# Two-layer conformer trunk with feed-forward, convolution and differential-attention blocks

A Trainium2 kernel in Tile, and a series of changes to it. Each change is traced through the code, then its result is given.

The kernel keeps 544 tokens of 1024 features in eight SBUF tiles `x[k]` and runs two layers over them, with feed-forward blocks around a convolution in the first and around differential attention in the second. Weight chunks stream through `wraw` on the sync queue, ScalarE and VectorE split each into a high and a low part, and TensorE sums three products per tile in PSUM. In the convolution the `D_T` tiles run 31 depthwise taps as elementwise work, the first two issued at once and the rest queued for `pop` to issue between projections, while the `P_T` tiles run them as matmuls in `pconv` with weights from the `wt` tag. The body stands inside `tc.manual_schedule()`, so each engine issues in the order written, and Tile adds the semaphores and hands out slots per tag.

## The inputs

The reference program's inputs, by name, type and shape:

~~~text
x_prompt: float32 [1, 512, 1024]
x_sample: float32 [1, 32, 1024]
cache_k: float32 [1, 1, 128, 16, 64]
cache_v: float32 [1, 1, 128, 8, 128]
state_conv: float32 [1, 1, 30, 1024]
ffn1_norm: float32 [2, 1024]
ffn1_w_gate: float32 [2, 1024, 2816]
ffn1_w_up: float32 [2, 1024, 2816]
ffn1_w_down: float32 [2, 2816, 1024]
mix_norm: float32 [2, 1024]
ffn2_norm: float32 [2, 1024]
ffn2_w_gate: float32 [2, 1024, 2816]
ffn2_w_up: float32 [2, 1024, 2816]
ffn2_w_down: float32 [2, 2816, 1024]
conv_w_pw1: float32 [1, 1024, 2048]
conv_b_pw1: float32 [1, 2048]
conv_w_dw: float32 [1, 31, 1024]
conv_b_dw: float32 [1, 1024]
conv_ln_g: float32 [1, 1024]
conv_ln_b: float32 [1, 1024]
conv_w_pw2: float32 [1, 1024, 1024]
conv_b_pw2: float32 [1, 1024]
attn_w_qkv: float32 [1, 1024, 3072]
attn_lambda_q1: float32 [1, 64]
attn_lambda_k1: float32 [1, 64]
attn_lambda_q2: float32 [1, 64]
attn_lambda_k2: float32 [1, 64]
attn_subln: float32 [1, 128]
attn_w_o: float32 [1, 1024, 1024]
final_norm: float32 [1024]
~~~

## The kernel

This version passes the check below.

~~~python
import math
from contextlib import ExitStack
import concourse.bass as bass
import concourse.tile as tile
from concourse import mybir
from concourse._compat import with_exitstack
from concourse.masks import make_identity
F32 = mybir.dt.float32
F32R = mybir.dt.float32r
AF = mybir.ActivationFunctionType
ALU = mybir.AluOpType
AX = mybir.AxisListType
P = 128
NPR = 512
NSM = 32
T = NPR + NSM
HT = T // 2
DM = 1024
KD = DM // P
DFF = 2816
KF = DFF // P
NH = 8
PAST = 128
CW = 31
ST = CW - 1
UE = ST + NPR + ST + NSM
EPS = 1e-6
LI = 0.8 - 0.6 * math.exp(-0.3)
BIG = -float(2.0 ** 100)
DCH = (8, 7, 7)
V_F1 = 0
V_MIX = 16
V_F2 = 32
V_FIN = 48
V_BPW1 = 56
V_BDW = 72
V_LNG = 80
V_LNB = 88
V_BPW2 = 96
V_SUB = 104
V_LAM = 105
V_DW = 109
V_BDX = V_DW + KD * CW
V_N = V_BDX + 4 * KD
SCHED = {
    False: dict(s=((3, 6, 10), (7, 10, 14), (12, 16, 20), (18, 22, 27)), vt=13, pv=31, sm=(5, 8, 12, 17),
                n=((22, 24), (34, 36)), f=(0, 0, 0), w=(4, 4, 4)),
    True: dict(s=((3, 5, 8), (6, 9, 12), (10, 13, 16), (14, 17, 20)), vt=10, pv=22, sm=(5, 7, 9, 13),
               n=((16, 18), (23, 24)), f=(0, 0, 0), w=(4, 4, 4)),
}
D_T = (0, 1, 2, 3)
P_T = (4, 5, 6, 7)
NU = (NPR + 2 * 32) // 4
NX = NU + 8
NJ = 9
@with_exitstack
def trunk_kernel(ctx, tc, xT, ckT, cv, stT, stP, wtp, vec, gu0, dn0, pw1, pw2, gu1, dn1,
                 gu2, dn2, qkv, wo, gu3, dn3, yT, kT, vT, cpT, csT):
    nc = tc.nc
    const = ctx.enter_context(tc.tile_pool(name="const", bufs=1))
    xp = ctx.enter_context(tc.tile_pool(name="xp", bufs=1))
    wraw = ctx.enter_context(tc.tile_pool(name="wraw", bufs=3))
    wsp = ctx.enter_context(tc.tile_pool(name="wsp", bufs=3))
    tp = ctx.enter_context(tc.tile_pool(name="tp", bufs=2))
    def f32(t):
        return t.bitcast(F32)
    def halves(t):
        return t.rearrange("p (a n) -> p a n", a=2)
    vecs = const.tile([P, V_N], F32, name="vecs")
    ident = const.tile([P, P], F32, name="ident")
    ones_d = const.tile([P, P], F32, name="ones_d")
    ones_e = const.tile([P, P], F32, name="ones_e")
    one_1 = const.tile([64, P], F32, name="one_1")
    eps_t = const.tile([P, 1], F32, name="eps_t")
    ones_m = const.tile([P, P], F32, name="ones_m")
    sel = const.tile([P, 64], F32, name="sel")
    neglam = const.tile([P, 1], F32, name="neglam")
    lamcol = const.tile([P, 1], F32, name="lamcol")
    subc = const.tile([P, 1], F32, name="subc")
    lprod = const.tile([64, 2], F32, name="lprod")
    lexp = const.tile([P, 2], F32, name="lexp")
    x = [xp.tile([P, T], F32, name=f"x{k}") for k in range(KD)]
    def vcol(c):
        return vecs[:, c:c + 1]
    chunks = []
    def add_rows(ap):
        for m in range(ap.shape[0]):
            chunks.append((ap[m], ap.shape[2]))
    def add_down(ap):
        for o in range(KD):
            c = 0
            for n in DCH:
                chunks.append((ap[o, :, c * P:(c + n) * P], n * P))
                c += n
    for g, d, mid in ((gu0, dn0, (pw1, pw2)), (gu1, dn1, ()), (gu2, dn2, (qkv, wo)), (gu3, dn3, ())):
        add_rows(g)
        add_down(d)
        for w in mid:
            add_rows(w)
    WMAX = 1024
    RAWB, LOOK = 3, 2
    raw_t, spl_t = {}, {}
    pos = {"load": 0, "split": 0, "get": 0}
    def w_load():
        i = pos["load"]
        if i >= len(chunks):
            return
        ap, n = chunks[i]
        t = wraw.tile([P, WMAX], F32, tag="wr", name="wr")
        nc.sync.dma_start(out=t[:, :n], in_=ap)
        raw_t[i] = t
        pos["load"] += 1
    def w_split():
        i = pos["split"]
        if i >= len(chunks):
            return
        n = chunks[i][1]
        r = raw_t.pop(i)
        hi = wsp.tile([P, WMAX], F32R, tag="whi", name="whi")
        lo = wsp.tile([P, WMAX], F32R, tag="wlo", name="wlo")
        nc.scalar.activation(out=hi[:, :n], in_=r[:, :n], func=AF.Copy)
        nc.vector.tensor_tensor(out=lo[:, :n], in0=r[:, :n], in1=f32(hi[:, :n]), op=ALU.subtract)
        spl_t[i] = (hi, lo)
        pos["split"] += 1
        w_load()
    def w_ahead(i):
        while pos["split"] <= min(i, len(chunks) - 1):
            w_split()
    def w_get(look=LOOK):
        i = pos["get"]
        pos["get"] += 1
        w_ahead(i + look)
        return spl_t.pop(i)
    def mm3(ps, w, c, xh, xl, first, last):
        hi, lo = w
        a = c * P
        wh, wl = hi[:, a:a + P], lo[:, a:a + P]
        for s in range(2):
            nc.tensor.matmul(out=ps[:, s, :HT], lhsT=wh, rhs=xh[:, s * HT:(s + 1) * HT],
                             start=first, stop=False)
        for s in range(2):
            nc.tensor.matmul(out=ps[:, s, :HT], lhsT=wh, rhs=xl[:, s * HT:(s + 1) * HT],
                             start=False, stop=False)
        for s in range(2):
            nc.tensor.matmul(out=ps[:, s, :HT], lhsT=wl, rhs=xh[:, s * HT:(s + 1) * HT],
                             start=False, stop=last)
    def pv(ps):
        return ps[:, :, :HT]
    xh, xl = {}, {}
    nst = {}
    def norm_tile(k, gc, split=True, sq=True):
        if split:
            h = xp.tile([P, T], F32R, tag=f"xh{k}", name=f"xh{k}")
            l = xp.tile([P, T], F32R, tag=f"xl{k}", name=f"xl{k}")
            nc.scalar.activation(out=h, in_=x[k], func=AF.Copy, scale=vcol(gc + k))
            nc.vector.scalar_tensor_tensor(out=l, in0=x[k], scalar=vcol(gc + k), in1=f32(h),
                                           op0=ALU.mult, op1=ALU.subtract)
            xh[k], xl[k] = h, l
        if sq:
            norm_sq(k)
    def norm_sq(k):
        if k == 0:
            nst["acc"] = tp.tile([P, T], F32, tag="acc", name="acc", bufs=1)
            nc.scalar.activation(out=nst["acc"], in_=x[k], func=AF.Square)
        else:
            sq = tp.tile([P, T], F32, tag="sq", name="sq", bufs=1)
            nc.scalar.activation(out=sq, in_=x[k], func=AF.Square)
            nc.vector.tensor_tensor(out=nst["acc"], in0=nst["acc"], in1=sq, op=ALU.add)
    def bcast_sum(ps, lhs, src, n=T):
        if n == T:
            for s in range(2):
                nc.tensor.matmul(out=ps[:, s, :HT], lhsT=lhs, rhs=src[:, s * HT:(s + 1) * HT],
                                 start=True, stop=True)
        else:
            nc.tensor.matmul(out=ps, lhsT=lhs, rhs=src, start=True, stop=True)
    def norm_fin(ps, table=AF.Silu):
        bcast_sum(ps, ones_d, nst["acc"])
        r = tp.tile([P, T], F32, tag="r", name="r", bufs=1)
        nc.scalar.activation(out=halves(r), in_=pv(ps), func=AF.Sqrt, bias=eps_t)
        if table is not None:
            nc.scalar.preload_act_table(table)
        nc.vector.reciprocal(out=r, in_=r)
        nst["r"] = r
    def split(src, h, l):
        nc.scalar.activation(out=h, in_=src, func=AF.Copy)
        nc.vector.tensor_tensor(out=l, in0=src, in1=f32(h), op=ALU.subtract)
    def proj(ps, w, last=None):
        for k in range(KD):
            mm3(ps, w, k, xh[k], xl[k], k == 0, k == KD - 1)
    def ffn(alloc, done, first=False):
        with tc.tile_pool(name="hp", bufs=1) as hp:
            hh, hl = [], []
            for m in range(KF):
                pg = alloc()
                w = w_get()
                if m == 0 and first:
                    for k in range(KD):
                        norm_sq(k)
                proj(pg, w)
                if m == 0 and not first:
                    norm_fin(alloc())
                pu = alloc()
                w = w_get()
                proj(pu, w)
                if m == 0 and first:
                    norm_fin(alloc())
                r = halves(nst["r"])
                g = tp.tile([P, T], F32, tag="g", name="g")
                u = tp.tile([P, T], F32, tag="u", name="u")
                nc.vector.tensor_tensor(out=halves(g), in0=pv(pg), in1=r, op=ALU.mult)
                nc.scalar.activation(out=g, in_=g, func=AF.Silu)
                nc.vector.tensor_tensor(out=halves(u), in0=pv(pu), in1=r, op=ALU.mult)
                nc.vector.tensor_tensor(out=g, in0=g, in1=u, op=ALU.mult)
                h = hp.tile([P, T], F32R, name=f"hh{m}")
                l = hp.tile([P, T], F32R, name=f"hl{m}")
                split(g, h, l)
                hh.append(h)
                hl.append(l)
            for o in range(KD):
                ps = alloc()
                k = 0
                for n in DCH:
                    w = w_get()
                    for c in range(n):
                        mm3(ps, w, c, hh[k], hl[k], k == 0, k == KF - 1)
                        k += 1
                nc.vector.scalar_tensor_tensor(out=halves(x[o]), in0=pv(ps), scalar=0.5, in1=halves(x[o]),
                                               op0=ALU.mult, op1=ALU.add)
                done(o)
    def conv(alloc, next_gc):
        with tc.tile_pool(name="cp", bufs=1) as cp, \
             tc.tile_pool(name="dp", bufs=1, space=bass.MemoryType.DRAM) as dp:
            conv_body(alloc, next_gc, cp, dp)
    def conv_body(alloc, next_gc, cp, dp):
        NO = UE - ST
        taps = []
        u_t, c_t, x_t = {}, {}, {}
        wt = {}
        wtn = [0]
        def ct(tag, shape, dt=F32, bufs=1):
            return cp.tile(shape, dt, tag=tag, name=tag, bufs=bufs)
        def wt_load():
            i = wtn[0]
            if i < 4 * len(P_T):
                t = ct("wt", [P, NJ * P], bufs=4)
                nc.sync.dma_start(out=t, in_=wtp[i])
                wt[i] = t
                wtn[0] += 1
        def pop(n):
            for _ in range(min(n, len(taps))):
                taps.pop(0)()
        def queue_taps(j):
            e = u_t[j]
            acc = []
            def tap(t):
                if t == 0:
                    acc.extend((ct(f"c{j}", [P, NO]), ct(f"d{j}", [P, NO])))
                    c_t[j] = acc[0]
                a = acc[t % 2]
                wcol = vcol(V_DW + j * CW + t)
                if t == 0:
                    nc.scalar.activation(out=a, in_=e[:, t:t + NO], func=AF.Identity, scale=wcol, bias=vcol(V_BDW + j))
                elif t == 1:
                    nc.scalar.activation(out=a, in_=e[:, t:t + NO], func=AF.Copy, scale=wcol)
                else:
                    nc.vector.scalar_tensor_tensor(out=a, in0=e[:, t:t + NO], scalar=wcol, in1=a,
                                                   op0=ALU.mult, op1=ALU.add)
            tap(0)
            tap(1)
            for t in range(2, CW):
                taps.append(lambda t=t: tap(t))
            taps.append(lambda: nc.vector.tensor_tensor(out=acc[0], in0=acc[0], in1=acc[1], op=ALU.add))
        def segs(j, dst):
            c = c_t[j]
            if j in D_T:
                return [(dst[:, 0:NPR], c[:, 0:NPR]), (dst[:, NPR:T], c[:, NPR + ST:NO])]
            out = []
            for d0, d1, n0, n1 in ((0, NPR, 0, 128), (NPR, T, 136, 144)):
                out.append((dst[:, d0:d1].rearrange("q (n p) -> q n p", p=4),
                            c[:, :, n0:n1].rearrange("q p n -> q n p")))
            return out
        def pw1_pair(j, first):
            pg = alloc()
            proj(pg, w_get())
            if first:
                norm_fin(alloc(), AF.Sigmoid)
            r = halves(nst["r"])
            a = tp.tile([P, T], F32, tag="u", name="a")
            g = tp.tile([P, T], F32, tag="g", name="g")
            nc.vector.tensor_tensor(out=halves(g), in0=pv(pg), in1=r, op=ALU.mult)
            nc.scalar.activation(out=g, in_=g, func=AF.Sigmoid, bias=vcol(V_BPW1 + KD + j))
            pop(5)
            pa = alloc()
            proj(pa, w_get())
            nc.vector.tensor_tensor(out=halves(a), in0=pv(pa), in1=r, op=ALU.mult)
            if j in D_T:
                e = ct(f"u{j}", [P, UE])
                nc.gpsimd.memset(e[:, 0:ST], 0.0)
                nc.gpsimd.dma_start(out=e[:, ST + NPR:2 * ST + NPR], in_=stT[:, j, :])
                for d0, s0, n in ((ST, 0, NPR), (2 * ST + NPR, NPR, NSM)):
                    nc.vector.scalar_tensor_tensor(out=e[:, d0:d0 + n], in0=a[:, s0:s0 + n],
                                                   scalar=vcol(V_BPW1 + j), in1=g[:, s0:s0 + n],
                                                   op0=ALU.add, op1=ALU.mult)
                nc.gpsimd.dma_start(out=cpT[:, j, :], in_=e[:, NPR:NPR + ST])
                nc.gpsimd.dma_start(out=csT[:, j, :], in_=e[:, UE - ST:UE])
                u_t[j] = e
                queue_taps(j)
            else:
                e = ct(f"u{j}", [P, 4, NU])
                nc.gpsimd.dma_start(out=e[:, :, 128:136], in_=stP[:, j])
                for d0, s0, n in ((0, 0, 128), (136, NPR, 8)):
                    nc.vector.scalar_tensor_tensor(out=e[:, :, d0:d0 + n].rearrange("q s n -> q n s"),
                                                   in0=a[:, s0:s0 + 4 * n].rearrange("q (n s) -> q n s", s=4),
                                                   scalar=vcol(V_BPW1 + j),
                                                   in1=g[:, s0:s0 + 4 * n].rearrange("q (n s) -> q n s", s=4),
                                                   op0=ALU.add, op1=ALU.mult)
                d = dp.tile([4, 4, 32, NU], F32, tag="du", name="du", bufs=2)
                for q in range(4):
                    nc.sync.dma_start(out=d[q].rearrange("s c n -> c s n"), in_=e[32 * q:32 * q + 32])
                xt = ct("X", [P, 4, NX], bufs=3)
                nc.gpsimd.memset(xt[:, :, 0:8], 0.0)
                nc.sync.dma_start(out=xt[:, :, 8:NX], in_=d.rearrange("g s c n -> (s c) g n"))
                x_t[j] = xt
                cs = ct("cs", [P, 64], bufs=2)
                for z, n0 in ((0, 120), (32, 136)):
                    nc.gpsimd.tensor_copy(out=cs[:, z:z + 32].rearrange("q (n s) -> q n s", s=4),
                                          in_=e[:, :, n0:n0 + 8].rearrange("q s n -> q n s"))
                nc.gpsimd.dma_start(out=cpT[:, j, :], in_=cs[:, 2:32])
                nc.gpsimd.dma_start(out=csT[:, j, :], in_=cs[:, 34:64])
            pop(5)
        def pconv(j):
            ps = alloc()
            xt = x_t.pop(j)
            cv_sb = ct("cvP", [P, 4, NU], bufs=2)
            b = 4 * P_T.index(j)
            for q in range(4):
                o = ps[:, q % 2, (q // 2) * 256:(q // 2) * 256 + NU]
                w = wt.pop(b + q)
                for t in range(NJ):
                    nc.tensor.matmul(out=o, lhsT=w[:, t * P:(t + 1) * P], rhs=xt[:, q, t:t + NU],
                                     start=t == 0, stop=t == NJ - 1)
                wt_load()
            for q in range(4):
                o = ps[:, q % 2, (q // 2) * 256:(q // 2) * 256 + NU]
                nc.scalar.activation(out=cv_sb[:, q, :], in_=o, func=AF.Identity, bias=vcol(V_BDX + 4 * j + q))
            d = dp.tile([4, 4, 32, NU], F32, tag="dc", name="dc", bufs=2)
            nc.sync.dma_start(out=d.rearrange("g p c n -> (p c) g n"), in_=cv_sb)
            c = ct(f"c{j}", [P, 4, NU])
            for q in range(4):
                nc.sync.dma_start(out=c[32 * q:32 * q + 32], in_=d[q].rearrange("p c n -> c p n"))
            c_t[j] = c
        dtl = {}
        mu = ct("mu", [P, T])
        sde = ct("sde", [P, T])
        sqe = ct("sqe", [P, T])
        def center(j, eng):
            t = ct(f"d{j}", [P, T])
            for (o, i_), (m, _) in zip(segs(j, t), segs(j, mu)):
                eng.tensor_tensor(out=o, in0=i_, in1=m, op=ALU.subtract)
            dtl[j] = t
        def square(j, accum):
            t = dtl[j]
            q = ct("sqc", [P, T], bufs=2)
            nc.scalar.activation(out=q, in_=t, func=AF.Square)
            if accum == 0:
                nc.gpsimd.tensor_copy(out=sde, in_=t)
                nc.gpsimd.tensor_copy(out=sqe, in_=q)
            elif accum == 1:
                nc.gpsimd.tensor_tensor(out=sde, in0=sde, in1=t, op=ALU.add)
                nc.gpsimd.tensor_tensor(out=sqe, in0=sqe, in1=q, op=ALU.add)
            return q
        def acc_mm(ps, src, first, last):
            for s in range(2):
                nc.tensor.matmul(out=ps[:, s, :HT], lhsT=ones_d, rhs=src[:, s * HT:(s + 1) * HT],
                                 start=first, stop=last)
        for _ in range(4):
            wt_load()
        csum = ct("csum", [P, T])
        for j in range(KD):
            pw1_pair(j, j == 0)
            if j == P_T[2]:
                pconv(P_T[0])
                pop(10)
        while len(taps) > 2 * (CW - 1):
            pop(1)
        for n, j in enumerate(D_T[:2]):
            for o, i_ in segs(j, csum):
                if n == 0:
                    nc.gpsimd.tensor_copy(out=o, in_=i_)
                else:
                    nc.gpsimd.tensor_tensor(out=o, in0=o, in1=i_, op=ALU.add)
        pconv(P_T[1])
        pop(12)
        pm = alloc()
        for s in range(2):
            nc.tensor.matmul(out=pm[:, s, :HT], lhsT=ones_m, rhs=csum[:, s * HT:(s + 1) * HT], start=True, stop=True)
        nc.scalar.activation(out=halves(mu), in_=pv(pm), func=AF.Copy)
        center(D_T[0], nc.gpsimd)
        center(D_T[1], nc.gpsimd)
        center(P_T[0], nc.gpsimd)
        while len(taps) > CW - 1:
            pop(1)
        pconv(P_T[2])
        square(D_T[0], 0)
        square(D_T[1], 1)
        center(D_T[2], nc.gpsimd)
        center(P_T[1], nc.gpsimd)
        pop(12)
        pconv(P_T[3])
        square(P_T[0], 1)
        square(D_T[2], 1)
        square(P_T[1], 1)
        pop(len(taps))
        late = (P_T[2], D_T[3], P_T[3])
        pd = alloc()
        pq = alloc()
        for n, j in enumerate(late):
            center(j, nc.vector)
            q = square(j, 2)
            if n == 1:
                acc_mm(pd, sde, False, False)
                acc_mm(pq, sqe, False, False)
            acc_mm(pd, dtl[j], n == 0, n == len(late) - 1)
            acc_mm(pq, q, n == 0, n == len(late) - 1)
        d2 = ct("csum", [P, T])
        rs = ct("mu", [P, T])
        nb = ct("sde", [P, T])
        nc.scalar.activation(out=halves(d2), in_=pv(pd), func=AF.Square)
        nc.scalar.preload_act_table(AF.Sqrt)
        nc.vector.tensor_tensor(out=halves(rs), in0=pv(pq), in1=halves(d2), op=ALU.subtract)
        nc.scalar.activation(out=rs, in_=rs, func=AF.Sqrt, bias=eps_t)
        nc.scalar.preload_act_table(AF.Silu)
        nc.vector.reciprocal(out=rs, in_=rs)
        nc.vector.scalar_tensor_tensor(out=halves(nb), in0=pv(pd), scalar=-1.0, in1=halves(rs),
                                       op0=ALU.mult, op1=ALU.mult)
        yh, yl = [], []
        def y_lo(j):
            l = ct(f"c{j}", [P, T], F32R)
            nc.vector.tensor_tensor(out=l, in0=dtl[j], in1=f32(yh[j]), op=ALU.subtract)
            yl.append(l)
        for j in range(KD):
            t = dtl[j]
            nc.vector.tensor_tensor(out=t, in0=t, in1=rs, op=ALU.mult)
            nc.vector.tensor_tensor(out=t, in0=t, in1=nb, op=ALU.add)
            if j:
                y_lo(j - 1)
            nc.scalar.activation(out=t, in_=t, func=AF.Silu, scale=vcol(V_LNG + j), bias=vcol(V_LNB + j))
            h = ct(f"u{j}", [P, T], F32R)
            nc.scalar.activation(out=h, in_=t, func=AF.Copy)
            yh.append(h)
        y_lo(KD - 1)
        pss = [alloc() for _ in range(4)]
        for k in range(KD):
            if k % 2 == 0:
                w = w_get()
            for q in range(4):
                mm3(pss[q], w, (k % 2) * 4 + q, yh[k], yl[k], k == 0, k == KD - 1)
        def fin(o, ps):
            nc.vector.scalar_tensor_tensor(out=halves(x[o]), in0=pv(ps), scalar=vcol(V_BPW2 + o),
                                           in1=halves(x[o]), op0=ALU.add, op1=ALU.add)
        for o in range(4):
            fin(o, pss[o])
        for o in range(4):
            norm_tile(o, next_gc)
        for o in range(4, KD):
            ps = alloc()
            w = w_get()
            for k in range(KD):
                mm3(ps, w, k, yh[k], yl[k], k == 0, k == KD - 1)
            fin(o, ps)
            norm_tile(o, next_gc)
    def attn(mm, at, done):
        with tc.tile_pool(name="ap", bufs=1) as ap:
            attn_body(mm, at, done, ap)
    def attn_body(mm, at, done, ap):
        sc = 0.125
        st = {}
        oh, ol = {}, {}
        def A(tag, shape, dt=F32, bufs=1):
            return ap.tile(shape, dt, tag=tag, name=tag, bufs=bufs)
        pl = at()
        nc.vector.tensor_tensor(out=lprod[:, 0:1], in0=vecs[0:64, V_LAM:V_LAM + 1],
                                in1=vecs[0:64, V_LAM + 1:V_LAM + 2], op=ALU.mult)
        nc.vector.tensor_tensor(out=lprod[:, 1:2], in0=vecs[0:64, V_LAM + 2:V_LAM + 3],
                                in1=vecs[0:64, V_LAM + 3:V_LAM + 4], op=ALU.mult)
        nc.tensor.matmul(out=pl[:, 0:2], lhsT=one_1, rhs=lprod, start=True, stop=True)
        nc.scalar.activation(out=lexp, in_=pl[:, 0:2], func=AF.Exp)
        nc.vector.scalar_tensor_tensor(out=neglam, in0=lexp[:, 1:2], scalar=-LI, in1=lexp[:, 0:1],
                                       op0=ALU.add, op1=ALU.subtract)
        nc.vector.memset(lamcol, 1.0)
        for p0 in (32, 96):
            nc.vector.tensor_copy(out=lamcol[p0:p0 + 32, :], in_=neglam[p0:p0 + 32, :])
        nc.vector.tensor_scalar(out=subc, in0=vcol(V_SUB), scalar1=1.0 - LI, scalar2=None, op0=ALU.mult)
        ck = A("ck", [P, NH * PAST])
        cvt = A("cv", [P, NH * P])
        nc.gpsimd.dma_start(out=ck, in_=ckT)
        nc.gpsimd.dma_start(out=cvt, in_=cv)
        def fin_q(h):
            ps = st.pop(("m", h, 0))
            qf = tp.tile([P, T], F32, tag="g", name="qf")
            nc.vector.tensor_tensor(out=halves(qf), in0=pv(ps), in1=halves(nst["r"]), op=ALU.mult)
            qh, ql = A("qh", [P, NPR], F32R, 2), A("ql", [P, NPR], F32R, 2)
            split(qf[:, :NPR], qh, ql)
            qz = A("qz", [P, 64], F32, 2)
            nc.gpsimd.memset(qz, 0.0)
            nc.gpsimd.tensor_copy(out=qz[0:64, 0:32], in_=qf[0:64, NPR:T])
            nc.gpsimd.tensor_copy(out=qz[64:128, 32:64], in_=qf[64:128, NPR:T])
            st[h] = {"qh": qh, "ql": ql, "qz": qz}
        def fin_k(h):
            ps = st.pop(("m", h, 1))
            kf = tp.tile([P, T], F32, tag="u", name="kf")
            nc.vector.tensor_tensor(out=halves(kf), in0=pv(ps), in1=halves(nst["r"]), op=ALU.mult)
            nc.gpsimd.dma_start(out=kT[:, h, :], in_=kf)
            kh, kl = A("kh", [P, NPR], F32R, 2), A("kl", [P, NPR], F32R, 2)
            split(kf[:, :NPR], kh, kl)
            ks = A("ks", [P, NSM], F32, 2)
            nc.gpsimd.tensor_copy(out=ks, in_=kf[:, NPR:T])
            st[h].update(ks=ks, kh=kh, kl=kl)
        def fin_v(h):
            ps = st.pop(("m", h, 2))
            vf = tp.tile([P, T], F32, tag="g", name="vf")
            nc.vector.tensor_tensor(out=halves(vf), in0=pv(ps), in1=halves(nst["r"]), op=ALU.mult)
            nc.gpsimd.dma_start(out=vT[:, h, :], in_=vf)
            st[h]["vf"] = vf
        def vtrans(h):
            d = st[h]
            p = at()
            for i in range(4):
                nc.tensor.transpose(p[:, i * P:(i + 1) * P], d["vf"][:, i * P:(i + 1) * P], ident)
            vh, vl = A("vh", [P, NPR], F32R, 2), A("vl", [P, NPR], F32R, 2)
            split(p, vh, vl)
            p2 = at()
            nc.tensor.transpose(p2[0:NSM, 0:P], d["vf"][:, NPR:T], ident)
            vs = A("vs", [P, P], F32, 2)
            nc.scalar.activation(out=vs[0:NSM, :], in_=p2[0:NSM, 0:P], func=AF.Copy)
            d.update(vh=vh, vl=vl, vs=vs)
        def small(tag):
            return tp.tile([P, 2], F32, tag=tag, name=tag, bufs=3)
        def sm_a(srcs, n, e):
            m = len(srcs)
            mx, nm, sm = small("mx"), small("nm"), small("sm")
            for c, p in enumerate(srcs):
                nc.vector.reduce_max(out=mx[:, c:c + 1], in_=p, axis=AX.X)
            nc.vector.tensor_scalar(out=nm[:, :m], in0=mx[:, :m], scalar1=-sc, scalar2=None, op0=ALU.mult)
            for c, p in enumerate(srcs):
                nc.scalar.activation(out=e[c][:, :n], in_=p, func=AF.Exp, scale=sc,
                                     bias=nm[:, c:c + 1], accum_out=sm[:, c:c + 1])
            return sm
        def s_a(h, i):
            d = st[h]
            n = P * (i + 1)
            p = [at(), at()]
            for c in range(2):
                pr = slice(c * 64, c * 64 + 64)
                qs = slice(i * P, i * P + P)
                for z, (a, b) in enumerate((("qh", "kh"), ("qh", "kl"), ("ql", "kh"))):
                    nc.tensor.matmul(out=p[c][:, :n], lhsT=d[a][pr, qs], rhs=d[b][pr, :n],
                                     start=z == 0, stop=z == 2)
                nc.vector.memset(p[c][0:64, n - 64:n], BIG)
            e = [A(f"e{c}", [P, 512], F32, 2) for c in range(2)]
            sm = sm_a([p[0][:, :n], p[1][:, :n]], n, e)
            d["s", i] = (e, sm)
        def s_b(h, i):
            d = st[h]
            n = P * (i + 1)
            e, sm = d.pop(("s", i))
            cf = small("cf")
            nc.vector.reciprocal(out=cf, in_=sm)
            nc.vector.tensor_tensor(out=cf[:, 1:2], in0=cf[:, 1:2], in1=neglam, op=ALU.mult)
            nc.scalar.activation(out=e[1][:, :n], in_=e[1][:, :n], func=AF.Copy, scale=cf[:, 1:2])
            nc.vector.scalar_tensor_tensor(out=e[0][:, :n], in0=e[0][:, :n], scalar=cf[:, 0:1], in1=e[1][:, :n],
                                           op0=ALU.mult, op1=ALU.add)
            d["a", i] = e[0]
        def atr(h, i):
            d = st[h]
            a = d.pop(("a", i))
            n = i + 1
            p = at()
            for kb in range(n):
                nc.tensor.transpose(p[:, kb * P:(kb + 1) * P], a[:, kb * P:(kb + 1) * P], ident)
            if i == 0:
                d["aT"] = [A(f"aT{z}", [P, 4 * 416], F32R) for z in range(2)]
            src = p[:, :n * P].rearrange("q (b n) -> q b n", n=P)
            th, tl = [t.rearrange("q (x n) -> q x n", n=P)[:, i:i + 3 * i + 1:3, :] if i else
                      t.rearrange("q (x n) -> q x n", n=P)[:, 0:1, :] for t in d["aT"]]
            nc.scalar.activation(out=th, in_=src, func=AF.Copy)
            nc.vector.tensor_tensor(out=tl, in0=src, in1=f32(th), op=ALU.subtract)
        def pvs(h):
            d = st[h]
            p = at()
            th, tl = d["aT"]
            for kb in range(4):
                q = slice(kb * P, NPR)
                ks = slice(kb * P, (kb + 1) * P)
                aq = slice(kb * 512, kb * 384 + NPR)
                for z, (a, b) in enumerate(((d["vh"], th), (d["vh"], tl), (d["vl"], th))):
                    nc.tensor.matmul(out=p[:, q], lhsT=a[:, ks], rhs=b[:, aq],
                                     start=(kb == 0 and z == 0), stop=(kb == 3 and z == 2))
            if "of" not in d:
                d["of"] = A("of", [P, T], F32, 3)
            nc.scalar.activation(out=d["of"][:, :NPR], in_=p, func=AF.Copy)
        def ss_a(j):
            p = at()
            for a in range(2):
                d = st[2 * j + a]
                rows = slice(64 * a, 64 * a + 64)
                nc.tensor.matmul(out=p[rows, 0:PAST], lhsT=d["qz"], rhs=ck[:, (2 * j + a) * PAST:(2 * j + a + 1) * PAST],
                                 start=True, stop=True)
                nc.tensor.matmul(out=p[rows, PAST:PAST + NSM], lhsT=d["qz"], rhs=d["ks"],
                                 start=True, stop=True)
            n = PAST + NSM
            e = A("es", [P, n])
            st["s"] = (e, sm_a([p[:, :n]], n, [e]))
        def ss_b(j):
            e, sm = st.pop("s")
            cf = small("cf")
            nc.vector.reciprocal(out=cf[:, 0:1], in_=sm[:, 0:1])
            nc.vector.tensor_tensor(out=cf[:, 0:1], in0=cf[:, 0:1], in1=lamcol, op=ALU.mult)
            nc.vector.tensor_scalar(out=e, in0=e, scalar1=cf[:, 0:1], scalar2=None, op0=ALU.mult)
            st["e"] = e
        def st_(j):
            e = st.pop("e")
            p = at()
            nc.tensor.matmul(out=p[:, 0:64], lhsT=e[:, 0:PAST], rhs=sel, start=True, stop=True)
            nc.tensor.matmul(out=p[0:NSM, 64:128], lhsT=e[:, PAST:PAST + NSM], rhs=sel, start=True, stop=True)
            aT = A("aTs", [P, 128])
            nc.vector.tensor_copy(out=aT[:, 0:64], in_=p[:, 0:64])
            nc.vector.tensor_copy(out=aT[0:NSM, 64:128], in_=p[0:NSM, 64:128])
            st["aTs"] = aT
        def sv_(j):
            aT = st.pop("aTs")
            p = at()
            for a in range(2):
                h = 2 * j + a
                o = p[:, a * NSM:(a + 1) * NSM]
                nc.tensor.matmul(out=o, lhsT=cvt[:, h * P:(h + 1) * P],
                                 rhs=aT[:, 32 * a:32 * a + 32], start=True, stop=False)
                nc.tensor.matmul(out=o, lhsT=st[h]["vs"][0:NSM, :],
                                 rhs=aT[0:NSM, 64 + 32 * a:96 + 32 * a], start=False, stop=True)
            for a in range(2):
                d = st[2 * j + a]
                if "of" not in d:
                    d["of"] = A("of", [P, T], F32, 3)
                nc.vector.tensor_copy(out=d["of"][:, NPR:T], in_=p[:, a * NSM:(a + 1) * NSM])
        def hn_a(h):
            d = st[h]
            of = d["of"]
            sq = tp.tile([P, T], F32, tag="acc", name="sqo", bufs=1)
            nc.scalar.activation(out=sq, in_=of, func=AF.Square)
            y = tp.tile([P, T], F32, tag="sq", name="rv", bufs=1)
            z = A("rz", [P, T])
            for c in range(2):
                p = at()
                nc.tensor.matmul(out=p[:, :HT], lhsT=ones_e, rhs=sq[:, c * HT:(c + 1) * HT], start=True, stop=True)
                nc.scalar.activation(out=z[:, c * HT:(c + 1) * HT], in_=p[:, :HT], func=AF.Identity, bias=eps_t)
            nc.scalar.activation(out=y, in_=z, func=AF.Ln)
            nc.scalar.activation(out=y, in_=y, func=AF.Exp, scale=-0.5)
            nc.vector.scalar_tensor_tensor(out=z, in0=z, scalar=-0.5, in1=y, op0=ALU.mult, op1=ALU.mult)
            d["n"] = (y, z)
        def hn_b(h):
            d = st.pop(h)
            of = d["of"]
            y, z = d["n"]
            nc.vector.tensor_tensor(out=z, in0=z, in1=y, op=ALU.mult)
            nc.vector.scalar_tensor_tensor(out=y, in0=z, scalar=1.5, in1=y, op0=ALU.add, op1=ALU.mult)
            nc.vector.scalar_tensor_tensor(out=of, in0=of, scalar=subc, in1=y, op0=ALU.mult, op1=ALU.mult)
            oh[h], ol[h] = A(f"oh{h}", [P, T], F32R), A(f"ol{h}", [P, T], F32R)
            split(of, oh[h], ol[h])
        ev = []
        def at_step(t, f, *a):
            ev.append((t, len(ev), f, a))
        w0 = pos["get"]
        for h in range(NH):
            b = 24 * h + 16
            c = SCHED[h == NH - 1]
            for i, ts in enumerate(c["s"]):
                for t, f in zip(ts, (s_a, s_b, atr)):
                    at_step(b + t, f, h, i)
            at_step(b + c["vt"], vtrans, h)
            at_step(b + c["pv"], pvs, h)
            if h % 2:
                for t, f in zip(c["sm"], (ss_a, ss_b, st_, sv_)):
                    at_step(b + t, f, h // 2)
                for g, ts in enumerate(c["n"]):
                    for t, f in zip(ts, (hn_a, hn_b)):
                        at_step(b + t, f, h - 1 + g)
            for i, f in enumerate((fin_q, fin_k, fin_v)):
                at_step(24 * h + 8 * i + 8 + c["f"][i], f, h)
                at_step(24 * h + 8 * i + c["w"][i], w_ahead, w0 + 3 * h + i + LOOK)
        ev.sort(key=lambda e: (e[0], e[1]))
        now = [0]
        def run_due(lim):
            while ev and ev[0][0] <= lim:
                _, _, f, a = ev.pop(0)
                f(*a)
        def step():
            now[0] += 1
            run_due(now[0])
        for h in range(NH):
            for t in range(3):
                ps = mm()
                st["m", h, t] = ps
                w = w_get(0)
                for k in range(KD):
                    mm3(ps, w, k, xh[k], xl[k], k == 0, k == KD - 1)
                    if k == KD - 1:
                        if h == 0 and t == 0:
                            norm_fin(mm(), None)
                            nc.scalar.preload_act_table_set("natural_log_exp_and_others")
                    step()
        ps2 = [mm(), mm()]
        w2 = [w_get(), w_get(1)]
        for kr in (range(NH - 2), range(NH - 2, NH - 1), range(NH - 1, NH)):
            if kr[0] == NH - 1:
                run_due(10 ** 6)
            for o in range(2):
                for k in kr:
                    while k not in oh:
                        step()
                    mm3(ps2[o], w2[o], k, oh[k], ol[k], k == 0, k == NH - 1)
                    step()
        for o in range(KD):
            if o < 2:
                ps = ps2[o]
            else:
                ps = mm()
                w = w_get()
                for k in range(NH):
                    mm3(ps, w, k, oh[k], ol[k], k == 0, k == NH - 1)
            nc.vector.tensor_tensor(out=halves(x[o]), in0=pv(ps), in1=halves(x[o]), op=ALU.add)
            done(o)
    def final(al):
        def done(o):
            sq = tp.tile([P, T], F32, tag="sq", name="sq", bufs=1)
            if o == 0:
                nst["acc"] = tp.tile([P, T], F32, tag="acc", name="acc", bufs=1)
                nc.scalar.activation(out=nst["acc"], in_=x[o], func=AF.Square)
            else:
                nc.scalar.activation(out=sq, in_=x[o], func=AF.Square)
                if o < KD - 1:
                    nc.vector.tensor_tensor(out=nst["acc"], in0=nst["acc"], in1=sq, op=ALU.add)
            nst["last"] = sq
            nc.scalar.activation(out=x[o], in_=x[o], func=AF.Copy, scale=vcol(V_FIN + o))
        ffn(al, done)
        with tc.tile_pool(name="yp", bufs=1) as yp:
            ps = al()
            for s, src in ((0, nst["acc"]), (1, nst["last"])):
                for z in range(2):
                    nc.tensor.matmul(out=ps[:, z, :HT], lhsT=ones_d, rhs=src[:, z * HT:(z + 1) * HT],
                                     start=s == 0, stop=s == 1)
            r = tp.tile([P, T], F32, tag="r", name="r", bufs=1)
            nc.scalar.activation(out=halves(r), in_=pv(ps), func=AF.Sqrt, bias=eps_t)
            nc.vector.reciprocal(out=r, in_=r)
            for k in range(KD):
                e = nc.gpsimd if k in (2, 5) else nc.vector
                t = yp.tile([P, T], F32, name=f"y{k}")
                e.tensor_tensor(out=t, in0=x[k], in1=r, op=ALU.mult)
                (nc.sync if k % 2 else nc.scalar).dma_start(out=yT[:, k, :], in_=t)
    with tc.manual_schedule():
        nc.scalar.preload_act_table(AF.Silu)
        nc.sync.dma_start(out=vecs, in_=vec)
        for k in range(KD):
            nc.sync.dma_start(out=x[k], in_=xT[:, k, :])
            if k == 0:
                w_load()
        for _ in range(RAWB - 1):
            w_load()
        make_identity(nc, ident)
        nc.vector.memset(ones_d, 1.0 / DM)
        nc.vector.memset(ones_e, 1.0 / P)
        nc.vector.memset(one_1, 1.0)
        nc.vector.memset(eps_t, EPS)
        nc.vector.memset(ones_m, 1.0 / (2 * P))
        nc.vector.memset(sel, 0.0)
        for a in range(2):
            for c in range(2):
                p0 = 64 * a + 32 * c
                nc.vector.tensor_copy(out=sel[p0:p0 + 32, 32 * a:32 * a + 32], in_=ident[p0:p0 + 32, p0:p0 + 32])
        for k in range(KD):
            norm_tile(k, V_F1, sq=False)
            if k == 0:
                w_split()
        def psum(n, shape, pool, tag, bufs):
            def f():
                return pool.tile(shape, F32, tag=tag, name=tag, bufs=bufs)
            return f
        with tc.tile_pool(name="psa", bufs=4, space=bass.MemoryType.PSUM) as pp:
            al = psum(4, [P, 2, 512], pp, "a", 4)
            ffn(al, lambda o: norm_tile(o, V_MIX), True)
            conv(al, V_F2)
            ffn(al, lambda o: norm_tile(o, V_F1 + KD))
            ffn(al, lambda o: norm_tile(o, V_MIX + KD))
        with tc.tile_pool(name="psb", bufs=2, space=bass.MemoryType.PSUM) as pp:
            attn(psum(2, [P, 2, 512], pp, "m", 2), psum(4, [P, 512], pp, "t", 4), lambda o: norm_tile(o, V_F2 + KD))
        with tc.tile_pool(name="psc", bufs=4, space=bass.MemoryType.PSUM) as pp:
            al = psum(4, [P, 2, 512], pp, "c", 4)
            final(al)
def _stripes(w, order=None):
    import numpy as np
    k, m = w.shape
    a = w.reshape(k // P, P, m // P, P).transpose(2, 1, 0, 3).reshape(m // P, P, (k // P) * P)
    return a if order is None else a[np.asarray(order)]
def kernel(**inputs):
    import numpy as np
    import concourse.bacc as bacc
    from concourse.bass_utils import run_bass_kernel_spmd
    I = {n: np.asarray(v) for n, v in inputs.items()}
    def cols(v):
        return np.asarray(v).reshape(-1, P).T
    def feat(a):
        return np.asarray(a).reshape(a.shape[0], KD, P).transpose(2, 1, 0)
    pad = [np.concatenate([I[n][0], np.zeros(64, I[n].dtype)])[:, None]
           for n in ("attn_lambda_q1", "attn_lambda_k1", "attn_lambda_q2", "attn_lambda_k2")]
    dw = I["conv_w_dw"][0].T.reshape(KD, P, CW).transpose(1, 0, 2).reshape(P, KD * CW)
    bd = I["conv_b_dw"][0].reshape(KD, 4, 1, 32)
    bdx = np.broadcast_to(bd, (KD, 4, 4, 32)).transpose(2, 3, 0, 1).reshape(P, KD * 4)
    stp = np.concatenate([np.zeros((2, DM), np.float32), I["state_conv"][0, 0]], axis=0)
    stp = stp.reshape(8, 4, KD, P).transpose(3, 2, 1, 0)
    wd = I["conv_w_dw"][0].reshape(CW, KD, 4, 32)
    wtp = np.zeros((len(P_T), 4, P, NJ * P), np.float32)
    ar = np.arange(32)
    for n, t in enumerate(P_T):
        for j in range(NJ):
            for a in range(4):
                for b in range(4):
                    k = 4 * j + a - b - 2
                    if 0 <= k < CW:
                        for q in range(4):
                            wtp[n, q, a * 32 + ar, j * P + b * 32 + ar] = wd[k, t, q]
    wtp = wtp.reshape(4 * len(P_T), P, NJ * P)
    vec = np.concatenate([cols(I["ffn1_norm"]), cols(I["mix_norm"]), cols(I["ffn2_norm"]),
                          cols(I["final_norm"]), cols(I["conv_b_pw1"]), cols(I["conv_b_dw"]),
                          cols(I["conv_ln_g"]), cols(I["conv_ln_b"]), cols(I["conv_b_pw2"]),
                          cols(I["attn_subln"])] + pad + [dw, bdx], axis=1)
    x = np.concatenate([I["x_prompt"][0], I["x_sample"][0]], axis=0)
    pair = [i for j in range(KD) for i in (j + KD, j)]
    trip = [i for j in range(NH) for i in (j, j + NH, j + 2 * NH)]
    def gate_up(n, i):
        g, u = _stripes(I[n + "_w_gate"][i]), _stripes(I[n + "_w_up"][i])
        return np.stack([g, u], axis=1).reshape(2 * KF, P, DM)
    w2 = I["conv_w_pw2"][0]
    pw2 = np.concatenate([w2[:, :512].reshape(4, 2, P, 512).transpose(0, 2, 1, 3).reshape(4, P, DM),
                          _stripes(w2[:, 512:])])
    arr = {
        "xT": feat(x),
        "ckT": I["cache_k"][0, 0].reshape(PAST, NH, P).transpose(2, 1, 0).reshape(P, NH * PAST),
        "cv": I["cache_v"][0, 0].reshape(PAST, NH * P),
        "stT": feat(I["state_conv"][0, 0]),
        "stP": stp, "wtp": wtp,
        "vec": vec,
        "gu0": gate_up("ffn1", 0), "dn0": _stripes(I["ffn1_w_down"][0]),
        "pw1": _stripes(I["conv_w_pw1"][0], pair), "pw2": pw2,
        "gu1": gate_up("ffn2", 0), "dn1": _stripes(I["ffn2_w_down"][0]),
        "gu2": gate_up("ffn1", 1), "dn2": _stripes(I["ffn1_w_down"][1]),
        "qkv": _stripes(I["attn_w_qkv"][0], trip), "wo": _stripes(I["attn_w_o"][0]),
        "gu3": gate_up("ffn2", 1), "dn3": _stripes(I["ffn2_w_down"][1]),
    }
    arr = {n: np.ascontiguousarray(v) for n, v in arr.items()}
    outs = {"yT": [P, KD, T], "kT": [P, NH, T], "vT": [P, NH, T], "cpT": [P, KD, ST], "csT": [P, KD, ST]}
    nc = bacc.Bacc("TRN2", target_bir_lowering=False, num_devices=1)
    aps = {n: nc.dram_tensor(n, v.shape, mybir.dt.from_np(v.dtype), kind="ExternalInput").ap() for n, v in arr.items()}
    aps.update({n: nc.dram_tensor(n, s, F32, kind="ExternalOutput").ap() for n, s in outs.items()})
    with tile.TileContext(nc) as tc:
        trunk_kernel(tc, **aps)
    res = run_bass_kernel_spmd(nc, [arr], core_ids=[0]).results[0]
    def tok(a):
        return np.ascontiguousarray(np.asarray(a).transpose(2, 1, 0).reshape(a.shape[2], -1))
    y, k, v = tok(res["yT"]), tok(res["kT"]), tok(res["vT"])
    return (y[None, :NPR], y[None, NPR:],
            k[:NPR].reshape(1, 1, NPR, 2 * NH, 64), v[:NPR].reshape(1, 1, NPR, NH, P),
            tok(res["cpT"])[None, None],
            k[NPR:].reshape(1, 1, NSM, 2 * NH, 64), v[NPR:].reshape(1, 1, NSM, NH, P),
            tok(res["csT"])[None, None])
~~~

## The check

Each version is built for the chip and then run in the instruction-level simulator with its race detector on. The run must end, and the outputs must be finite and agree with the reference within bounds. A version can fail by a data race (a PSUM bank conflict among them), a semaphore race, a deadlock, NaN or inf, wrong values, a read of memory that it has not written, or a refusal by the build. The simulator fills memory that was never written with NaN and refuses most reads of bytes that still belong to an earlier tile. Tile gives a tile its slot at its first write; tiles of one tag take their slots in the order in which the code first writes them, while other ready work may be reordered; a deadlock over slots is found when the kernel is built.

## Change 1, to the kernel above

~~~diff
--- before.py
+++ after.py
@@ -265,11 +265,10 @@
                 else:
                     nc.vector.scalar_tensor_tensor(out=a, in0=e[:, t:t + NO], scalar=wcol, in1=a,
                                                    op0=ALU.mult, op1=ALU.add)
-            tap(0)
-            tap(1)
-            for t in range(2, CW):
+            for t in range(CW):
                 taps.append(lambda t=t: tap(t))
-            taps.append(lambda: nc.vector.tensor_tensor(out=acc[0], in0=acc[0], in1=acc[1], op=ALU.add))
+            taps.append(lambda: nc.vector.scalar_tensor_tensor(out=acc[0], in0=acc[0], scalar=vcol(V_BDW + j),
+                                                               in1=acc[1], op0=ALU.add, op1=ALU.add))
         def segs(j, dst):
             c = c_t[j]
             if j in D_T:
~~~

The change defers the first two taps of each `D_T` tile into the `taps` queue with the others, and makes the closing combine a `scalar_tensor_tensor` that adds `vcol(V_BDW + j)` as well as `acc[1]`. Two things are to be checked: whether the `D_T[0]` and `D_T[1]` combines are issued before `csum` reads their tiles, and whether the depthwise bias enters each `c_t[j]` exactly once.

Each `D_T` tile now queues 32 entries, taps 0 to 30 and the combine, 128 in all. `pw1_pair(0)` pops 5, because its first `pop(5)` finds the queue empty. The seven later calls pop 10 each, and the `pop(10)` after `pconv(P_T[0])` brings the count to 85. `taps.pop(0)` takes from the front, so the first 64 entries, both combines included, are issued before the `csum` loop. The queue holds 43, and `while len(taps) > 2 * (CW - 1)` finds nothing to drain. The first place holds.

`tap(0)` still runs with `func=AF.Identity, scale=wcol, bias=vcol(V_BDW + j)`. The Trainium skill's ScalarE page gives this as func(scale * in + bias), so `acc[0]` starts with the bias in it. The new combine then forms `acc[0]` plus `vcol(V_BDW + j)` plus `acc[1]`.

The bias therefore enters the four `D_T` tiles twice, and the `P_T` tiles once through `V_BDX`. The excess differs per channel, so `center` does not remove it, and `yT`, `kT` and `vT` inherit it. `cpT` and `csT` are copied before the taps.

Verdict: it gives wrong values.

Result: the version gave wrong values.

~~~text
output 0 (1, 512, 1024): relative error 2.424e-01 (under 2e-2 is asked for); farthest at (0, 2, 752): -2554.4912109375 for 702.591796875
output 1 (1, 32, 1024): relative error 2.535e-01 (under 2e-2 is asked for); farthest at (0, 5, 634): -828.0100708007812 for 1726.27783203125
output 2 (1, 1, 512, 16, 64): relative error 1.479e-02 (under 2e-2 is asked for); farthest at (0, 0, 0, 11, 23): -13.56508731842041 for -18.935245513916016
output 3 (1, 1, 512, 8, 128): relative error 1.485e-02 (under 2e-2 is asked for); farthest at (0, 0, 0, 1, 14): 5.883406162261963 for 0.9674010276794434
output 4 (1, 1, 30, 1024): relative error 1.905e-06 (under 2e-2 is asked for); farthest at (0, 0, 26, 112): 19.37959861755371 for 19.378889083862305
[cut]
~~~

## Change 2, to the kernel above

~~~diff
--- before.py
+++ after.py
@@ -254,22 +254,19 @@
             acc = []
             def tap(t):
                 if t == 0:
-                    acc.extend((ct(f"c{j}", [P, NO]), ct(f"d{j}", [P, NO])))
+                    acc.extend((ct(f"c{j}", [P, NO]), ct("acc1", [P, NO])))
                     c_t[j] = acc[0]
                 a = acc[t % 2]
                 wcol = vcol(V_DW + j * CW + t)
-                if t == 0:
-                    nc.scalar.activation(out=a, in_=e[:, t:t + NO], func=AF.Identity, scale=wcol, bias=vcol(V_BDW + j))
-                elif t == 1:
-                    nc.scalar.activation(out=a, in_=e[:, t:t + NO], func=AF.Copy, scale=wcol)
+                if t < 2:
+                    nc.vector.tensor_scalar(out=a, in0=e[:, t:t + NO], scalar1=wcol, scalar2=None, op0=ALU.mult)
                 else:
                     nc.vector.scalar_tensor_tensor(out=a, in0=e[:, t:t + NO], scalar=wcol, in1=a,
                                                    op0=ALU.mult, op1=ALU.add)
-            tap(0)
-            tap(1)
-            for t in range(2, CW):
+            for t in range(CW):
                 taps.append(lambda t=t: tap(t))
-            taps.append(lambda: nc.vector.tensor_tensor(out=acc[0], in0=acc[0], in1=acc[1], op=ALU.add))
+            taps.append(lambda: nc.vector.scalar_tensor_tensor(out=acc[0], in0=acc[0], scalar=vcol(V_BDW + j),
+                                                               in1=acc[1], op0=ALU.add, op1=ALU.add))
         def segs(j, dst):
             c = c_t[j]
             if j in D_T:
@@ -381,7 +378,7 @@
             if j == P_T[2]:
                 pconv(P_T[0])
                 pop(10)
-        while len(taps) > 2 * (CW - 1):
+        while len(taps) > 2 * (CW + 1):
             pop(1)
         for n, j in enumerate(D_T[:2]):
             for o, i_ in segs(j, csum):
@@ -398,7 +395,7 @@
         center(D_T[0], nc.gpsimd)
         center(D_T[1], nc.gpsimd)
         center(P_T[0], nc.gpsimd)
-        while len(taps) > CW - 1:
+        while len(taps) > CW + 1:
             pop(1)
         pconv(P_T[2])
         square(D_T[0], 0)
~~~

The change shares one `acc1` accumulator among the `D_T` tiles, queues all taps, runs taps 0 and 1 on VectorE, moves the bias into the closing combine and raises two drain limits. Two things are to be checked: whether each tile's combine precedes the next tile's first write of `acc1`, and whether every `c_t[j]` holds all taps and the bias once before `csum` or `center` reads it.

Each tile now appends 32 entries, taps 0 to 30 and the combine, and `pop` takes them from the front. All are VectorE instructions, and `acc1` is first written by tap 1 when it is popped. Tile 0's combine is entry 32 and tile 1's tap 1 is entry 34, and so on for each successor. Under `tc.manual_schedule()` the last reader of one `acc1` thus precedes the next writer on the same queue. One slot suffices, and nothing in between needs the later `acc1`.

Taps 0 and 1 are bare multiplies, taps 2 to 30 accumulate by parity, and the combine adds `vcol(V_BDW + j)` once. Before `csum` 85 of 128 entries are popped; `D_T[0]` and `D_T[1]` need 64. `pop(12)` makes 97, and `center(D_T[2], nc.gpsimd)` needs 96. The limits of 64 and 32 are whole tiles, so they would also suffice alone. `pop(len(taps))` finishes `D_T[3]` before the `late` loop.

The `cp` tags total about 101,000 bytes per partition beside about 109,300, inside the roughly 208 KiB of the Trainium skill's SBUF page.

Verdict: it passes the check.

Result: the version passed the check.

## Change 3, on top of change 2

~~~diff
--- before.py
+++ after.py
@@ -242,7 +242,7 @@
         def wt_load():
             i = wtn[0]
             if i < 4 * len(P_T):
-                t = ct("wt", [P, NJ * P], bufs=4)
+                t = ct("wt", [P, NJ * P], bufs=3)
                 nc.sync.dma_start(out=t, in_=wtp[i])
                 wt[i] = t
                 wtn[0] += 1
@@ -314,7 +314,7 @@
                 d = dp.tile([4, 4, 32, NU], F32, tag="du", name="du", bufs=2)
                 for q in range(4):
                     nc.sync.dma_start(out=d[q].rearrange("s c n -> c s n"), in_=e[32 * q:32 * q + 32])
-                xt = ct("X", [P, 4, NX], bufs=3)
+                xt = ct("X", [P, 4, NX], bufs=2)
                 nc.gpsimd.memset(xt[:, :, 0:8], 0.0)
                 nc.sync.dma_start(out=xt[:, :, 8:NX], in_=d.rearrange("g s c n -> (s c) g n"))
                 x_t[j] = xt
@@ -331,7 +331,7 @@
             cv_sb = ct("cvP", [P, 4, NU], bufs=2)
             b = 4 * P_T.index(j)
             for q in range(4):
-                o = ps[:, q % 2, (q // 2) * 256:(q // 2) * 256 + NU]
+                o = ps[:, q // 2, (q % 2) * 256:(q % 2) * 256 + NU]
                 w = wt.pop(b + q)
                 for t in range(NJ):
                     nc.tensor.matmul(out=o, lhsT=w[:, t * P:(t + 1) * P], rhs=xt[:, q, t:t + NU],
~~~

The change cuts the `wt` tag to three buffers and the `X` tag to two, and swaps the bank and column indices of the `ps` slice that the `pconv` matmuls write. Two things are to be checked: whether each `wt` and `X` slot can be released before the tag's next first write must proceed, and whether each `q` activation reads the `ps` slice its matmuls wrote.

`for _ in range(4): wt_load()` issues four DMAs on `nc.sync` into new `wt` tiles before the first `pw1_pair`. Three slots serve the first three. The fourth needs the slot of `wt[0]`, whose readers are the nine `q == 0` matmuls of `pconv(P_T[0])`. Those matmuls take `rhs=xt[:, q, t:t + NU]`, and that `xt` is filled by `nc.sync.dma_start(out=xt[:, :, 8:NX], ...)` in `pw1_pair(4)`. Under `tc.manual_schedule()` that DMA stands behind the fourth `wt` load on the sync queue. So the load waits for the matmuls, the matmuls wait for `xt`, and `xt` waits for the load. The build deadlocks. The third `X` tile would wait for `pconv(P_T[0])` too, but its operands would be queued earlier; that wait is not reached.

The matmul loop now writes `ps[:, q // 2, (q % 2) * 256:...]`, while the activation loop still reads `ps[:, q % 2, (q // 2) * 256:...]`. For `q` of 1 and 2 these are each other's regions, so two channel groups would be exchanged. That is a second fault, but the slot deadlock stops the build before any value exists.

Verdict: it deadlocks.

Result: the version deadlocked.

~~~text
DeadlockException: Deadlock detected!
Tile wt_4129 (needed by I-4130, InstDMACopy from kernel.py::246) is waiting for a slot of tag 'wt' (without tag= or offset=, a tile's tag is its name) of pool 'cp' (bufs=3); all of that tag's slots are held by wt_4123, wt_4125, wt_4127.
If the tiles on a line above must be live at the same time, raise bufs= for their tag or give some of them another tag.
  line 860, in kernel: with tile.TileContext(nc) as tc:
~~~

## Change 4, on top of change 2

~~~diff
--- before.py
+++ after.py
@@ -263,10 +263,11 @@
                 else:
                     nc.vector.scalar_tensor_tensor(out=a, in0=e[:, t:t + NO], scalar=wcol, in1=a,
                                                    op0=ALU.mult, op1=ALU.add)
-            for t in range(CW):
+            tap(0)
+            tap(1)
+            for t in range(2, CW):
                 taps.append(lambda t=t: tap(t))
-            taps.append(lambda: nc.vector.scalar_tensor_tensor(out=acc[0], in0=acc[0], scalar=vcol(V_BDW + j),
-                                                               in1=acc[1], op0=ALU.add, op1=ALU.add))
+            taps.append(lambda: nc.vector.tensor_tensor(out=acc[0], in0=acc[0], in1=acc[1], op=ALU.add))
         def segs(j, dst):
             c = c_t[j]
             if j in D_T:
~~~

The change issues `tap(0)` and `tap(1)` directly in `queue_taps` again, queues only the later taps, and makes the closing combine a plain `tensor_tensor` add of the two accumulators. Two things are to be checked: whether the depthwise bias at `V_BDW` is added once to each `D_T` tile, and whether all queued uses of one tile's `acc1` precede the next tile's first write of it.

Taps 0 and 1 are `nc.vector.tensor_scalar` multiplies with no bias, a form kept from the version it starts from. The closing entry becomes `nc.vector.tensor_tensor(out=acc[0], in0=acc[0], in1=acc[1], op=ALU.add)`. No line reads `V_BDW` columns any more, so the bias would enter the `D_T` tiles zero times. That would give wrong values, but only in a kernel that builds.

`acc1` has one slot. `queue_taps` issues `tap(0)` and `tap(1)` directly and queues 30 entries per tile. By the time tile 1 is queued, the second `pop(5)` of `pw1_pair(0)` and the first of `pw1_pair(1)` have issued taps 2 to 11 of tile 0. Odd taps 13 to 29, nine of them, and the closing add still use tile 0's `acc1`.

VectorE then meets `tap(1)` of tile 1, which first writes a new `acc1` and waits for that slot. The ten accesses that would release it stand behind it on VectorE, which issues in written order. The lo subtract of the next `w_split` stands behind too, so the three `wr` tiles stay held. The build deadlocks.

Verdict: it deadlocks.

Result: the version deadlocked.

~~~text
DeadlockException: Deadlock detected!
Tile wr_4411 (needed by I-4412, InstDMACopy from kernel.py::110) is waiting for a slot of tag 'wr' (without tag= or offset=, a tile's tag is its name) of pool 'wraw' (bufs=3); all of that tag's slots are held by wr_4203, wr_4275, wr_4339.
Tile acc1_4398 (needed by I-4400, InstTensorScalarPtr from kernel.py::262) is waiting for a slot of tag 'acc1' (without tag= or offset=, a tile's tag is its name) of pool 'cp' (bufs=1); all of that tag's slots are held by acc1_4262.
If the tiles on a line above must be live at the same time, raise bufs= for their tag or give some of them another tag.
  line 861, in kernel: with tile.TileContext(nc) as tc:
~~~

## Change 5, on top of change 2

~~~diff
--- before.py
+++ after.py
@@ -129,7 +129,8 @@
     def w_get(look=LOOK):
         i = pos["get"]
         pos["get"] += 1
-        w_ahead(i + look)
+        while pos["split"] <= min(i + look, len(chunks) - 1):
+            w_split()
         return spl_t.pop(i)
     def mm3(ps, w, c, xh, xl, first, last):
         hi, lo = w
@@ -242,7 +243,7 @@
         def wt_load():
             i = wtn[0]
             if i < 4 * len(P_T):
-                t = ct("wt", [P, NJ * P], bufs=4)
+                t = ct("wt", [P, NJ * P], bufs=3)
                 nc.sync.dma_start(out=t, in_=wtp[i])
                 wt[i] = t
                 wtn[0] += 1
@@ -331,7 +332,7 @@
             cv_sb = ct("cvP", [P, 4, NU], bufs=2)
             b = 4 * P_T.index(j)
             for q in range(4):
-                o = ps[:, q % 2, (q // 2) * 256:(q // 2) * 256 + NU]
+                o = ps[:, q // 2, (q % 2) * 256:(q % 2) * 256 + NU]
                 w = wt.pop(b + q)
                 for t in range(NJ):
                     nc.tensor.matmul(out=o, lhsT=w[:, t * P:(t + 1) * P], rhs=xt[:, q, t:t + NU],
~~~

The change writes the `w_ahead` loop inline in `w_get`, cuts the `wt` tag to three buffers, and swaps the bank and column indices of the `ps` slice that the `pconv` matmuls write. Two things are to be checked: whether each `q` activation in `pconv` reads the `ps` slice its matmuls wrote, and whether the four opening `wt_load` calls can proceed with three `wt` slots.

The matmul loop of `pconv` now writes `ps[:, q // 2, (q % 2) * 256:(q % 2) * 256 + NU]`. The activation loop still reads `ps[:, q % 2, (q // 2) * 256:(q // 2) * 256 + NU]`. For `q == 1` the matmuls fill bank 0 at column 256 and the activation reads bank 1 at column 0, which `q == 2` filled; `q == 2` reads the reverse. Channel groups 1 and 2 would be exchanged, a fault of values that needs a built kernel to appear. The loop written into `w_get` has the bound `i + look` that `w_ahead` received, so splits and loads keep their order.

The four opening `wt_load` calls put four DMAs on `nc.sync`, and `wt` has three slots. The fourth waits for `wt[0]`, last read by the `q == 0` matmuls of `pconv(P_T[0])`. Those read `xt`, which `pw1_pair(4)` fills by a later `nc.sync.dma_start`. Under `tc.manual_schedule()` that DMA cannot pass the waiting load. Load, matmuls and `xt` wait on one another in a ring, and the build stops in a deadlock before any value is computed.

Verdict: it deadlocks.

Result: the version deadlocked.

~~~text
DeadlockException: Deadlock detected!
Tile wt_4129 (needed by I-4130, InstDMACopy from kernel.py::247) is waiting for a slot of tag 'wt' (without tag= or offset=, a tile's tag is its name) of pool 'cp' (bufs=3); all of that tag's slots are held by wt_4123, wt_4125, wt_4127.
If the tiles on a line above must be live at the same time, raise bufs= for their tag or give some of them another tag.
  line 861, in kernel: with tile.TileContext(nc) as tc:
~~~
